# A change to a kernel

A Trainium2 kernel in raw Bass. Each change is traced through the code before it is run; then its result is given, and at the end why.

## The inputs

From the reference program:

~~~python
D_MODEL = 2048
BATCH = 1
SEQ = 256
DEPTH = 1
CHUNK = 64
Q_BLOCK = 128
N_MIXERS = 3
RMS_EPS = 1e-6
SB_HEADS = 16
SB_HEAD_DIM = D_MODEL // SB_HEADS
HG_HEADS = 16
HG_KEY_DIM = D_MODEL // HG_HEADS
HG_VAL_DIM = D_MODEL // HG_HEADS
HG_WIDTH = HG_HEADS * HG_KEY_DIM
MLA_HEADS = 16
MLA_NOPE = 128
MLA_ROPE = 64
MLA_V = 128
MLA_Q_RANK = 768
MLA_KV_RANK = 512
ROPE_THETA = 10000.0
D_FF = 4 * D_MODEL
MIX_WIDTH = D_MODEL
POOL_WIDTH = MIX_WIDTH // 2
POOL_WINDOWS = (2, 4, 8, 16)
POOL_GROUPS = len(POOL_WINDOWS)
POOL_GROUP_DIM = POOL_WIDTH // POOL_GROUPS
NSA_HEADS = 16
NSA_HEAD_DIM = (MIX_WIDTH - POOL_WIDTH) // NSA_HEADS
NSA_KV_GROUPS = 4
NSA_Q_PER_KV = NSA_HEADS // NSA_KV_GROUPS
KV_WIDTH = NSA_KV_GROUPS * NSA_HEAD_DIM
N_BRANCH = 3
CMP_BLOCK = 32
CMP_STRIDE = 16
CMP_HIDDEN = 256
SEL_BLOCK = 64
N_SEL = 8
WINDOW = 512
FORCE_SCORE = 1e4
IN_SPLITS = (POOL_WIDTH, NSA_HEADS * NSA_HEAD_DIM) + (KV_WIDTH,) * 6 + (NSA_HEADS * N_BRANCH,)
REL_BUCKETS = 32
def setup_inputs(seed=0):
    out = dict(first_inputs(seed))
    for name, value in second_inputs(seed + 1).items():
        if name != "x":
            out[name + "_2"] = value
    return out
def setup_inputs(seed=0):
    import zlib
    import numpy as np
    out = dict(_drawn_inputs(seed))
    spreads = {}
    factors = {'mix_norm_w_2': 2.977,
     'q_norm_w_2': 8.0,
     'k_norm_w_2': 8.0,
     'cmp_k_pos_2': 5.661,
     'cmp_k_b1_2': 35.467,
     'cmp_v_b1_2': 64.0,
     'pool_scale_2': 8.637,
     'ffn_norm_w_2': 16.879,
     'ple_norm_w_2': 64.0,
     'rel_bias_2': 2.975,
     'cmp_v_pos_2': 8.0}
    for name, (base, spread) in spreads.items():
        noise = np.random.default_rng([zlib.crc32(name.encode()), seed]).standard_normal(out[name].shape)
        drawn = base * np.exp(spread * noise) if base else spread * noise
        out[name] = __import__('jax').numpy.asarray(drawn.astype(out[name].dtype))
    for name, factor in factors.items():
        out[name] = (out[name] * factor).astype(out[name].dtype)
    return out
~~~

## The kernel

This version passes the check below. Parts that the changes do not touch are left out, as marked.

~~~python
from contextlib import ExitStack
import numpy as np
import concourse.bass as bass
from concourse import mybir
P = 128
F32 = mybir.dt.float32
U32 = mybir.dt.uint32
ALU = mybir.AluOpType
ACT = mybir.ActivationFunctionType
AX_X = mybir.AxisListType.X
S = 256
D = 2048
MT = S // P
KC = D // P
# ... lines 15 to 20 left out
TRI_W = 384
D_FF = 8192
G, R, DK = 4, 4, 64
CMP_L, CMP_S, CMP_H = 32, 16, 256
NCMP = S // CMP_S - CMP_L // CMP_S + 1
CPAD = 16
POOL_W = 1024
WIN_REST = 48
PH, NK, TOPK = 8, 128, 16
# ... lines 30 to 84 left out
def build(nc, a, out, line_dram):
    with ExitStack() as ctx:
        def sem(name):
            return ctx.enter_context(nc.semaphore(name))
        placed = [(nc.sbuf_base + 63) // 64 * 64]
        def place(name, cols, dt=F32, offset=None):
            at_ = placed[0] if offset is None else offset
            if offset is None:
                placed[0] += (4 * cols + 31) // 32 * 32
            t = nc.alloc_sbuf_tensor_at(name, [P, cols], dt, offset=at_)
            return t, at_
        F32R = mybir.dt.float32r
        raw, raw_at = place("raw", 4 * 2048)
        wh, wh_at = place("wh", 4 * 1024, F32R)
# ... lines 99 to 106 stand in the diff
        hTh, _ = place("hTh", 32 * S, F32R, offset=big_at)
        hTl, _ = place("hTl", 32 * S, F32R, offset=big_at + 4 * 32 * S)
        x_res, _ = place("x_res", MT * D)
        tmp, tmp_at = place("tmp", MT * D)
        tmp_r, _ = place("tmp_r", MT * D, F32R, offset=tmp_at)
        gbc, _ = place("gbc", D)
        cst, _ = place("cst", 4 * P + TRI_W + TOPK)
        gT = place("gT", 124)[0]
        rbc = place("rbc", S)[0]
        ss = place("ss", MT * NT)[0]
        ms = place("ms", MT)[0]
        rt = place("rt", MT)[0]
        rstd = place("rstd", MT)[0]
        ss_y = place("ss_y", MT * NT)[0]
        rsq1 = place("rsq1", MT)[0]
        rfin = place("rfin", MT)[0]
        rmix = place("rmix", MT)[0]
        relb = place("relb", 16)[0]
        qnw = place("qnw", DK)[0]
        knw = place("knw", DK)[0]
        psc, b1c, posT = gT[:, 80:88], gT[:, 88:92], gT[:, 92:124]
        gates = place("gates", MT * WIN_REST)[0]
        nrm = place("nrm", 3 * 64)[0]
        idx = gbc[:, 0:MT * SLOTS].bitcast(U32)
        gts = gbc[:, MT * SLOTS:2 * MT * SLOTS]
        idxc = place("idxc", GROUPS * EG, U32)[0]
        hcur = place("hcur", GROUPS * EG)[0]
        hgel = place("hgel", GROUPS * EG)[0]
        wcur = place("wcur", GROUPS * EG)[0]
        banks = [ctx.enter_context(nc.psum_tensor(f"bank{b}", [P, 512], F32)) for b in range(8)]
        ident, tri, ones, flip = (cst[:, n * P:(n + 1) * P] for n in range(4))
        neg = cst[:, 4 * P:4 * P + TRI_W]
        iota16 = cst[:, 4 * P + TRI_W:]
        def v3(t, o, x, y):
            return t[:, o:o + x * y].rearrange("p (x y) -> p x y", x=x)
        raw_half = [v3(raw, h * 1024, 2, 512) for h in range(8)]
        whv = [v3(wh, s * 1024, 2, 512) for s in range(4)]
        whf = [v3(wh[:, :].bitcast(F32), s * 1024, 2, 512) for s in range(4)]
        wlv = [v3(wl, s * 1024, 2, 512) for s in range(4)]
        Ahf = v3(Ah[:, :].bitcast(F32), 0, KC, S)
        hThf = hTh[:, :].bitcast(F32)
        xr = v3(x_res, 0, MT, D)
# ... lines 149 to 154 stand in the diff
        O_ = (v3(hTl, 1024, KC, S), v3(tmp_r, 0, KC, S))
        hTlf = hTl[:, :].bitcast(F32)
        U = v3(big, 0, MT, POOL_W)
        qn = big[:, 2048:4096].rearrange("p (m j r l d) -> p m j r l d", m=MT, j=2, r=R, l=2)
        qn3 = v3(big, 2048, MT * 16, DK)
        qTa = v3(big, 4096, 8, S)
        kvc = v3(big, 6144, MT, 512)
        kn = big[:, 7168:8192].rearrange("p (b m c) -> p b m c", b=2, m=MT)
        kn3 = v3(big, 7168, 16, DK)
        vn = big[:, 8192:9216].rearrange("p (b m c) -> p b m c", b=2, m=MT)
# ... lines 165 to 209 left out
        plew = v3(big, 0, 2, D)
        pin = v3(big, 4096, MT, 256)
        pT = v3(big, 4608, 2, S)
        sg = [[big[:, 5120 + (n * 2 + m) * 512:5120 + (n * 2 + m + 1) * 512] for m in range(MT)] for n in range(2)]
        w_landed = [sem(f"w_landed{s}") for s in range(4)]
        hi_done = sem("hi_done")
        split_done = sem("split_done")
        parts_used = sem("parts_used")
        a_hi = sem("a_hi")
        o_hi = sem("o_hi")
# ... lines 220 to 225 stand in the diff
        aux_evac = [sem(f"aux_evac{b}") for b in range(4)]
        cst_landed = sem("cst_landed")
        gain_landed = sem("gain_landed")
        x_landed = [sem(f"x_landed{n}") for n in range(NT)]
        diag_made = sem("diag_made")
        rbc_summed = sem("rbc_summed")
        rbc_ready = sem("rbc_ready")
        small_landed = sem("small_landed")
        gbc_landed = sem("gbc_landed")
        oh_landed = sem("oh_landed")
# ... lines 236 to 287 left out
        def aux(k):
            return banks[4 + k % 4]
# ... lines 290 to 294 left out
        def wait_acc_evac(eng, n, more=0):
            eng.wait_ge(acc_evac[n % 2], 2 * (n // 2) + 4 + more)
        block = ctx.enter_context(nc.Block())
        @block.sync
        def _(sp):
            def unit(j, q, dst, src, wait=True, d=0):
                if wait:
                    sp.wait_ge(split_done, 8 * j + 2 * q + 2 + d * 8)
# ... lines 303 to 308 left out
            for n in range(NT):
                cols = slice(n * 512, n * 512 + 512)
# ... lines 311 to 316 left out
            for half, (j1, j2) in enumerate(((J_W1, J_W2), (J_W1B, J_W2B))):
                for n in range(8):
                    job(j1 + n, a["mlp_w1"], half * 4096 + n * 512)
                for n in range(NT):
                    for kq in range(2):
                        job(j2 + 2 * n + kq, a["mlp_w2"], n * 512, k0=32 * half + 16 * kq)
# ... lines 323 to 344 left out
            sp.wait_ge(parts_used, used(J_WIN + 7))
# ... lines 346 to 357 left out
            sp.wait_ge(parts_used, used(J_WOUT))
# ... lines 359 to 378 left out
        def _(act):
# ... lines 380 to 396 left out
            def tile_squares(n, dst, junk=None):
                cols = slice(n * 512, n * 512 + 512)
                squares(xr, cols, lambda m: dst[:, m * NT + n:m * NT + n + 1],
                        [tm[:, m, cols] for m in range(MT)] if junk is None else junk)
# ... lines 401 to 403 left out
            def conv(j, hq, d=0, width=512):
                act.wait_ge(w_landed[hq // 2], landed(j, hq // 2, d))
                act.wait_ge(parts_used, 8 * j + hq + 1 + d * 8)
                nc.scalar.copy(whv[hq % 4][:, :, 0:width], raw_half[hq][:, :, 0:width]).then_inc(hi_done, 1)
# ... lines 408 to 410 left out
            def second(j, d=0, width=512, between=None, at=4):
                for hq in range(4, 8):
                    conv(j, hq, d, width)
                    if hq == at and between is not None:
                        between()
            def take_tile(name, gain, n):
                for c in range(4 * n, 4 * n + 4):
                    k = X[name] + c // 2
                    act.wait_ge(aux_done, k + 1)
                    nc.scalar.activation(Ah_v[:, c, :], aux(k)[:, (c % 2) * S:(c % 2 + 1) * S], ACT.Copy,
                                         scale=gT[:, 16 * gain + c:16 * gain + c + 1]).then_inc(a_hi, 1)
            def take_transposed(k0, gain):
                for c in range(KC):
                    act.wait_ge(aux_done, k0 + c // 2 + 1)
                    nc.scalar.activation(Ah_v[:, c, :], aux(k0 + c // 2)[:, (c % 2) * S:(c % 2 + 1) * S], ACT.Copy,
# ... lines 426 to 446 left out
            def outputs_hi(g):
                for h in range(4):
                    k = X["sb"] + 12 * g + 8 + h
                    act.wait_ge(aux_done, k + 1)
                    nc.scalar.copy(O_[0][:, 4 * g + h, :], aux(k)[:, 0:S]).then_inc(o_hi, 1)
# ... lines 452 to 458 left out
            def values_evac(g):
                va = A_QKV + 3 * g + 2
                act.wait_ge(parts_used, used(J_QKV + 3 * g + 2))
                for m in range(MT):
                    nc.scalar.activation(V[:, m, :], banks[2 * (va % 2) + m][:, :], ACT.Copy, scale=rstd[:, m:m + 1]
                                         ).then_inc(acc_evac[va % 2], 1)
# ... lines 465 to 490 left out
                    take_tile("norm1", 1, n - 1)
                first(J_WO + n + 1)
                wait_acc_evac(act, A_WO + n)
                tile_squares(n, ss, spare[n])
            act.sem_inc(h_ready, 2)
            for half, (j1, j2, a1, a2) in enumerate(((J_W1, J_W2, A_W1, A_W2), (J_W1B, J_W2B, A_W1B, A_W2B))):
                for n in range(8):
                    second(j1 + n, between=(lambda: take_tile("norm1", 1, 3)) if half + n == 0 else None, at=5)
                    first(j1 + n + 1)
# ... lines 500 to 508 stand in the diff
                    for kq in range(2):
                        second(j2 + 2 * n + kq)
                        if half and n and kq == 0:
                            take_tile("norm2", 2, n - 1)
                        first(j2 + 2 * n + kq + 1)
                    if half:
                        wait_acc_evac(act, a2 + n)
                        tile_squares(n, ss)
                        act.wait_ge(x2_ready, 2 * n + 2)
# ... lines 518 to 520 left out
            for n in range(8):
# ... lines 522 to 529 left out
                act.wait_ge(parts_used, used(J_WIN + n))
                ps = [banks[2 * (n % 2) + m] for m in range(MT)]
                for m in range(MT):
                    if n < 2:
                        scaled_copy(U[:, m, n * 512:n * 512 + 512], ps[m][:, :], m).then_inc(acc_evac[n % 2], 1)
                    elif n < 4:
# ... lines 536 to 538 left out
                        q_raw.then_inc(acc_evac[n % 2], 1)
                    elif n == 4:
                        scaled_copy(kvc[:, m, :].rearrange("p (g v d) -> p v g d", g=G, v=2),
                                    ps[m][:, :].rearrange("p (v g d) -> p v g d", v=2, g=G), m).then_inc(acc_evac[n % 2], 1)
                    elif n < 7:
                        scaled_copy(kn[:, n - 5, m, :], ps[m][:, 0:256], m)
                        scaled_copy(vn[:, n - 5, m, :], ps[m][:, 256:512], m).then_inc(acc_evac[n % 2], 1)
                    else:
                        nc.scalar.activation(gates[:, m * WIN_REST:(m + 1) * WIN_REST], ps[m][:, 0:WIN_REST],
                                             ACT.Sigmoid, scale=rmix[:, m:m + 1]).then_inc(acc_evac[n % 2], 1)
# ... lines 549 to 552 left out
            for c in range(8):
                k = X["pool"] + c // 2
                act.wait_ge(aux_done, k + 1)
                nc.scalar.activation(Ah_v[:, c, :], aux(k)[:, (c % 2) * S:(c % 2 + 1) * S], ACT.Copy,
# ... lines 557 to 579 left out
            def take_turned(u):
# ... lines 581 to 584 left out
                nc.scalar.copy(pA[u % 4][:, 0:n, :], banks[4 + turn_use(u) % 2][:, 0:n * P].rearrange(
                    "p (n s) -> p n s", n=n)).then_inc(p_ready, 1)
            def out_hi(g):
                act.wait_ge(turned, out_turn_use(g) + 1)
                nc.scalar.copy(Ah_v[:, 8 + 2 * g:10 + 2 * g, :], banks[4 + out_turn_use(g) % 2][:, :].rearrange(
# ... lines 590 to 592 left out
            for s in range(40):
                if s < 32:
                    exps(s)
                if s == 1:
                    act.wait_ge(co_done, 2)
                    for n in range(2):
                        nc.scalar.copy(ob[:, 0, n * 512:n * 512 + 512], banks[n][:, :]).then_inc(co_taken[0], 1)
# ... lines 600 to 618 left out
            def take_scores(j, homes):
                for m in range(MT):
                    k = X["psc"] + 2 * j + m
                    act.wait_ge(aux_done, k + 1)
                    nc.scalar.copy(homes[m], aux(k)[:, :].rearrange("p (h k) -> p h k", h=4)).then_inc(aux_evac[k % 4], 1)
            for j in range(4):
# ... lines 625 to 636 left out
                act.wait_ge(parts_used, used(J_WQ + j))
                for b in range(2):
                    nc.scalar.copy(qp[j % 2][:, 2 * b:2 * b + 2, :], banks[2 * (j % 2) + b][:, :].rearrange(
                        "p (f s) -> p f s", f=2)).then_inc(acc_evac[j % 2], 1)
            nc.scalar.copy(eacc[:, 3072:4096], big[:, 5120:6144]).then_inc(scm_moved, 1)
            for m in range(MT):
                nc.scalar.copy(scr[1 + m][0], scm2[m]).then_inc(scm_moved, 1)
# ... lines 644 to 671 left out
            for n in range(NT):
# ... lines 673 to 675 left out
                act.wait_ge(parts_used, used(J_GATE + n))
                if n >= 2:
                    act.wait_ge(out_ready, 2 * (n - 1))
                for m in range(MT):
                    nc.scalar.activation(sg[n % 2][m], banks[2 * (n % 2) + m][:, :], ACT.Sigmoid
                                         ).then_inc(acc_evac[n % 2], 1)
        @block.vector
        def _(dve):
# ... lines 684 to 689 left out
            def rms(n, squares):
                dve.wait_ge(sq_done, squares)
                link(V_.tensor_reduce(ms[:, :], v3(ss, 0, MT, NT), AX_X, ALU.add))
                V_.tensor_scalar(ms[:, :], ms[:, :], 1.0 / D, EPS, ALU.mult, ALU.add).then_inc(ms_ready, 1)
                dve.wait_ge(rt_ready, n + 1)
                link(V_.reciprocal(rstd[:, :], rt[:, :]))
            def scale_rows():
                for m in range(MT):
                    V_.tensor_scalar(tm[:, m, :], xr[:, m, :], rstd[:, m:m + 1], None, ALU.mult).then_inc(scaled, 1)
            def take_transposed(k0, gain, h0):
                for c in range(KC):
                    if c % 2 == 0:
                        dve.wait_ge(a_hi, h0 + c + 2)
                    lo = V_.scalar_tensor_tensor(Al_v[:, c, :], aux(k0 + c // 2)[:, (c % 2) * S:(c % 2 + 1) * S],
                                                 gT[:, 16 * gain + c:16 * gain + c + 1], Ahf[:, c, :],
                                                 ALU.mult, ALU.subtract)
                    if c % 2:
                        lo.then_inc(aux_evac[(k0 + c // 2) % 4], 1)
            def conv(j, hq, d=0, width=512):
                split_jobs = j - (j > J_CMP)
                dve.wait_ge(hi_done, 8 * split_jobs + hq + 1 + d * 8)
                V_.tensor_tensor(wlv[hq % 4][:, :, 0:width], raw_half[hq][:, :, 0:width], whf[hq % 4][:, :, 0:width],
                                 ALU.subtract).then_inc(split_done, 1)
# ... lines 713 to 715 left out
            def second(j, d=0, width=512, between=None, at=4):
                for hq in range(4, 8):
                    conv(j, hq, d, width)
                    if hq == at and between is not None:
                        between()
            def take_tile(name, gain, h0, n):
                for c in range(4 * n, 4 * n + 4):
# ... lines 723 to 725 left out
                    lo = V_.scalar_tensor_tensor(Al_v[:, c, :], aux(k)[:, (c % 2) * S:(c % 2 + 1) * S],
                                                 gT[:, 16 * gain + c:16 * gain + c + 1], Ahf[:, c, :],
                                                 ALU.mult, ALU.subtract)
                    if c % 2:
                        lo.then_inc(aux_evac[k % 4], 1)
            def add_tile(end, a_index, n):
                dve.wait_ge(parts_used, end)
                cols = slice(n * 512, n * 512 + 512)
                for m in range(MT):
                    V_.tensor_tensor(xr[:, m, cols], xr[:, m, cols], banks[2 * (a_index % 2) + m][:, :], ALU.add
                                     ).then_inc(acc_evac[a_index % 2], 1)
            def add_scaled_tile(end, a_index, n, scale):
                dve.wait_ge(parts_used, end)
                cols = slice(n * 512, n * 512 + 512)
                for m in range(MT):
                    V_.scalar_tensor_tensor(xr[:, m, cols], banks[2 * (a_index % 2) + m][:, :], scale[:, m:m + 1],
                                            xr[:, m, cols], ALU.mult, ALU.add).then_inc(acc_evac[a_index % 2], 1)
            def add_to_scaled_tile(end, a_index, n, scale):
                dve.wait_ge(parts_used, end)
                cols = slice(n * 512, n * 512 + 512)
                for m in range(MT):
                    V_.scalar_tensor_tensor(xr[:, m, cols], xr[:, m, cols], scale[:, m:m + 1],
                                            banks[2 * (a_index % 2) + m][:, :], ALU.mult, ALU.add
                                            ).then_inc(acc_evac[a_index % 2], 1)
# ... lines 750 to 760 left out
            def row_factors():
                rms(0, 8)
                for m in range(MT):
                    V_.tensor_scalar(big[:, 2048 + m * P:2048 + (m + 1) * P], ident, rstd[:, m:m + 1], None, ALU.mult
                                     ).then_inc(diag_made, 1)
                dve.wait_ge(rbc_summed, 1)
                V_.tensor_copy(rbc[:, :], banks[4][:, 0:S]).then_inc(rbc_ready, 1)
# ... lines 768 to 774 left out
            def take_outputs(g):
                for h in range(4):
                    k = X["sb"] + 12 * g + 8 + h
                    dve.wait_ge(o_hi, 4 * g + h + 1)
                    at_ = slice((4 * g + h) * S, (4 * g + h + 1) * S)
                    hi = slice(1024 + (4 * g + h) * S, 1024 + (4 * g + h + 1) * S)
                    V_.tensor_tensor(tmp_r[:, at_], aux(k)[:, 0:S], hTlf[:, hi], ALU.subtract).then_inc(aux_evac[k % 4], 1)
            def masked_logits(g):
                for h in range(4):
                    k = X["sb"] + 12 * g + h
                    dve.wait_ge(aux_done, k + 1)
                    V_.tensor_tensor(zm[:, h, :], aux(k)[:, 0:TRI_W], neg, ALU.add).then_inc(aux_evac[k % 4], 1)
            for g in range(SB_GROUPS):
# ... lines 788 to 798 left out
                dve.wait_ge(parts_used, used(jq))
                for b in range(2):
                    V_.scalar_tensor_tensor(qT[:, 2 * b:2 * b + 2, :], banks[2 * (qa % 2) + b][:, :].rearrange(
                        "p (h s) -> p h s", h=2), SB_SCALE, rows, ALU.mult, ALU.mult).then_inc(acc_evac[qa % 2], 1)
                second(jq + 1)
                first(jq + 2)
                dve.wait_ge(parts_used, used(jq + 1))
                for b in range(2):
                    V_.tensor_tensor(kT[:, 2 * b:2 * b + 2, :], banks[2 * (ka % 2) + b][:, :].rearrange(
                        "p (h s) -> p h s", h=2), rows, ALU.mult).then_inc(acc_evac[ka % 2], 1)
                second(jq + 2, between=lambda: masked_logits(g), at=5)
                dve.wait_ge(soft_ready, 3 * g + 3)
                V_.scalar_tensor_tensor(sp, zm, 0.0, ee, ALU.max, ALU.add).then_inc(sp_ready, 1)
                first(jq + 3)
            log_weights(3)
            for n in range(NT):
                second(J_WO + n)
                if n == 0:
                    take_outputs(3)
                else:
                    take_tile("norm1", 1, H_NORM1, n - 1)
                first(J_WO + n + 1)
                add_tile(used(J_WO + n), A_WO + n, n)
            for half, (j1, j2, a1, a2) in enumerate(((J_W1, J_W2, A_W1, A_W2), (J_W1B, J_W2B, A_W1B, A_W2B))):
# ... lines 823 to 831 stand in the diff
                        link(V_.tensor_scalar(rsq1[:, :], rsq1[:, :], 1.0 / D, EPS, ALU.mult, ALU.add))
                        link(V_.reciprocal(rsq1[:, :], rsq1[:, :]))
                    dve.wait_ge(h_hi, 8 * half + n + 1)
                    cols = slice(n * 1024, n * 1024 + 1024)
                    V_.tensor_tensor(hTl[:, cols], h, hThf[:, cols], ALU.subtract).then_inc(h_ready, 1)
                for n in range(NT):
                    for kq in range(2):
                        second(j2 + 2 * n + kq)
                        if half and n and kq == 0:
                            take_tile("norm2", 2, H_NORM2, n - 1)
                        first(j2 + 2 * n + kq + 1)
                    add_scaled_tile(used(j2 + 2 * n + 1), a2 + n, n, rsq1)
                    if half:
# ... lines 845 to 847 left out
                        cols = slice(n * 512, n * 512 + 512)
                        for m in range(MT):
                            V_.tensor_tensor(xr[:, m, cols], xr[:, m, cols], gbc[:, cols], ALU.mult).then_inc(x2_ready, 1)
            def final_and_mix_norms():
                dve.wait_ge(sq_done, 30)
                link(V_.tensor_reduce(ms[:, :], v3(ss, 0, MT, NT), AX_X, ALU.add))
                V_.tensor_scalar(ms[:, :], ms[:, :], 1.0 / D, EPS, ALU.mult, ALU.add).then_inc(ms_ready, 1)
# ... lines 855 to 857 left out
                link(V_.tensor_reduce(ms[:, :], v3(ss_y, 0, MT, NT), AX_X, ALU.add))
                link(V_.tensor_tensor(ms[:, :], ms[:, :], rfin[:, :], ALU.mult))
                link(V_.tensor_tensor(ms[:, :], ms[:, :], rfin[:, :], ALU.mult))
                V_.tensor_scalar(ms[:, :], ms[:, :], 1.0 / D, EPS, ALU.mult, ALU.add).then_inc(ms_ready, 1)
                dve.wait_ge(rt_ready, 3)
                link(V_.reciprocal(rmix[:, :], rt[:, :]))
                V_.tensor_tensor(rmix[:, :], rmix[:, :], rfin[:, :], ALU.mult).then_inc(rmix_ready, 1)
# ... lines 865 to 882 left out
            def head_norm(t3, heads, at_, sq, n):
                link(V_.tensor_tensor(sq, t3, t3, ALU.mult))
                link(V_.tensor_reduce(nrm[:, at_:at_ + heads], sq, AX_X, ALU.add))
                V_.tensor_scalar(nrm[:, at_:at_ + heads], nrm[:, at_:at_ + heads], 1.0 / DK, EPS, ALU.mult, ALU.add
# ... lines 887 to 893 left out
            link(V_.tensor_tensor(qn3, qn3, r.broadcast_to((P, 32, DK)), ALU.mult))
            V_.scalar_tensor_tensor(qn3, qn3, DK ** -0.5, qnw[:, :].unsqueeze(1).broadcast_to((P, 32, DK)),
                                    ALU.mult, ALU.mult).then_inc(qk_norm, 1)
# ... lines 897 to 899 left out
            link(V_.tensor_tensor(kn3, kn3, r.broadcast_to((P, 16, DK)), ALU.mult))
            V_.tensor_tensor(kn3, kn3, knw[:, :].unsqueeze(1).broadcast_to((P, 16, DK)), ALU.mult
# ... lines 902 to 914 left out
            for g in range(G):
                for half in range(2):
                    src = cT[:, g, 16 * half:16 * half + 16 * NCMP].rearrange("p (c l) -> p c l", l=16)
                    last = V_.tensor_tensor(flat[:, 16 * half:16 * half + 16, g, 0:NCMP].rearrange("p l c -> p c l"), src,
                                            posT[:, 16 * half:16 * half + 16].unsqueeze(1).broadcast_to((P, NCMP, 16)),
                                            ALU.add)
# ... lines 921 to 926 left out
            for g in range(4):
# ... lines 928 to 930 left out
                for c in range(2 * g, 2 * g + 2):
                    lo = V_.scalar_tensor_tensor(Al_v[:, c, :], aux(k)[:, (c % 2) * S:(c % 2 + 1) * S], psc[:, c:c + 1],
                                                 Ahf[:, c, :], ALU.mult, ALU.subtract)
# ... lines 934 to 940 left out
            link(V_.tensor_tensor(kc2[:, 1, :], kc2[:, 0, :], kc2[:, 0, :], ALU.mult))
            link(V_.tensor_reduce(nrm[:, 48:49], kc2[:, 1, :], AX_X, ALU.add))
            V_.tensor_scalar(nrm[:, 48:49], nrm[:, 48:49], 1.0 / DK, EPS, ALU.mult, ALU.add).then_inc(head_ms, 1)
            dve.wait_ge(head_rt, 3)
            link(V_.reciprocal(nrm[:, 176:177], nrm[:, 112:113]))
            link(V_.scalar_tensor_tensor(kc2[:, 0, :], kc2[:, 0, :], nrm[:, 176:177], knw[:, :], ALU.mult, ALU.mult))
# ... lines 947 to 951 left out
            for l in range(2):
                k = X["csc"] + l
                dve.wait_ge(aux_done, k + 1)
                for q in range(MT):
                    off = 255 - P * q - (P - 1) + CMP_L - 1
                    for j in range(2):
                        bias = TB[:, (2 * j + l) * R:(2 * j + l) * R + R, off:off + CMP_S * (NCMP - 1) + 1:CMP_S]
                        pv = aux(k)[:, q * P:(q + 1) * P].rearrange("p (r j c) -> p r j c", r=R, j=2)
                        last = V_.tensor_tensor(csc[:, l, q, :, j, 0:NCMP], pv[:, :, j, 0:NCMP], bias, ALU.add)
# ... lines 961 to 969 left out
            link(V_.tensor_tensor(cex3, cex3, mask, ALU.mult))
            link(V_.tensor_reduce(nrm[:, 32:64], cex3, AX_X, ALU.add))
# ... lines 972 to 975 left out
            for l in range(2):
                for q in range(MT):
                    last = V_.tensor_tensor(rc[:, l, q, :, :].rearrange("p r j -> p j r"),
                                            rc[:, l, q, :, :].rearrange("p r j -> p j r"),
                                            gv[:, q, :, l, :, 0], ALU.mult)
# ... lines 981 to 983 left out
            for l in range(2):
                for q in range(MT):
                    for j in range(2):
                        last = V_.tensor_tensor(Pc[:, q, :, 2 * j + l, 0:CPAD], cexv[:, l, q, :, j, :],
                                                rc[:, l, q, :, j].unsqueeze(2).broadcast_to((P, R, CPAD)), ALU.mult)
# ... lines 989 to 998 left out
            def logits(u):
# ... lines 1000 to 1004 left out
                for b in range(2):
                    last = V_.tensor_tensor_reduce(
                        out=sA[u % 4][:, b, 0:w], in0=banks[6 + u % 2][:, b * S:b * S + w], in1=TB[:, 4 * g + r, S - w:S],
                        scale=-1.0, scalar=3e38, op0=ALU.add, op1=ALU.min,
                        accum_out=nrm[:, 2 * (u % 4) + b:2 * (u % 4) + b + 1])
                last.then_inc(s_ready, 1)
            def group_out(gq):
# ... lines 1012 to 1018 left out
                link(V_.tensor_tensor(c2, c2, gate, ALU.mult))
                dve.wait_ge(pv_done, 4 * gq + 4)
                link(V_.tensor_tensor(ot, banks[2 + gq % 2][:, :].rearrange("p (n d) -> p n d", n=8),
                                      c.unsqueeze(2).broadcast_to((P, 8, DK)), ALU.mult))
# ... lines 1023 to 1032 left out
            for s in range(40):
# ... lines 1034 to 1038 left out
                if s == 1:
                    dve.wait_ge(co_done, 4)
                    for n in range(2):
                        V_.tensor_copy(ob[:, 1, n * 512:n * 512 + 512], banks[2 + n][:, :]).then_inc(co_taken[1], 1)
# ... lines 1043 to 1098 left out
            def pair_keys(part, op, arg, res, oh):
# ... lines 1100 to 1105 left out
                for h in range(HH):
                    last = V_.tensor_tensor(oh4[:, h], oh4[:, h], f4[:, h, part, :].unsqueeze(1).broadcast_to(
                        (P, TOPK, TOPK)), ALU.mult)
                link(last)
                link(V_.tensor_reduce(res, oh, AX_X, ALU.add))
            def expert_numbers(m, hh):
                at_ = m * SLOTS + hh * SH
                V_.scalar_tensor_tensor(idx[:, at_:at_ + SH], i1, float(NK), i2, ALU.mult, ALU.add).then_inc(idx_ready, 1)
# ... lines 1114 to 1116 left out
            def expert_weights(m, hh):
                dve.wait_ge(best_exp, 2 * m + hh + 1)
                link(V_.tensor_reduce(bs[:, HH:2 * HH], bv, AX_X, ALU.add))
                link(V_.reciprocal(bs[:, 2 * HH:3 * HH], bs[:, HH:2 * HH]))
                at_ = m * SLOTS + hh * SH
                link(V_.tensor_tensor(gts[:, at_:at_ + SH].rearrange("p (h k) -> p h k", h=HH), bv,
                                      bs[:, 2 * HH:3 * HH].unsqueeze(2).broadcast_to((P, HH, TOPK)), ALU.mult))
# ... lines 1124 to 1136 left out
            for m in range(MT):
                link(V_.tensor_tensor(xn[:, m, :], xr[:, m, :], gbc[:, :], ALU.mult))
# ... lines 1139 to 1185 left out
            def dots(m, i, g):
                dve.wait_ge(u_landed[g], 16 * EG * (m * per + 1) + i * (16 * EG))
                for b in range(EG):
                    V_.tensor_tensor_reduce(out=ubuf[g][b], in0=ubuf[g][b], in1=xn[:, m, :], scale=1.0,
                                            scalar=0.0, op0=ALU.mult, op1=ALU.add,
                                            accum_out=hcur[:, g * EG + b:g * EG + b + 1]).then_inc(dots_done[g], 1)
            def weights(m, i, g):
                dve.wait_ge(gelu_done[g], m * per + 1 + i)
                V_.tensor_tensor(wcur[:, g * EG:(g + 1) * EG], hgel[:, g * EG:(g + 1) * EG],
                                 gts[:, bass.ds(i * (GROUPS * EG) + (m * SLOTS + g * EG), EG)], ALU.mult
# ... lines 1196 to 1198 left out
                for b in range(EG):
                    V_.tensor_scalar(diag[g][b], ident, wcur[:, g * EG + b:g * EG + b + 1], None, ALU.mult
                                     ).then_inc(diag_ready[g], 1)
            for m in range(MT):
# ... lines 1203 to 1223 left out
                for n in range(NT):
                    last = V_.tensor_copy(xr[:, m, n * 512:n * 512 + 512], banks[4 * m + n][:, :])
# ... lines 1226 to 1233 left out
            for n in range(NT):
# ... lines 1235 to 1238 left out
                for m in range(MT):
# ... lines 1240 to 1242 left out
                    V_.tensor_tensor(s, s, aux(k)[:, :], ALU.mult).then_inc(aux_evac[k % 4], 1)
                    wait_aux_evac(dve, k)
                    V_.tensor_tensor(xr[:, m, n * 512:n * 512 + 512], xr[:, m, n * 512:n * 512 + 512], s, ALU.add
                                     ).then_inc(out_ready, 1)
        @block.tensor
        def _(pe):
            def acc_free(n, more):
                pe.wait_ge(acc_evac[n % 2], 2 * (n // 2) + 2 + more)
            def rows_job(j, n, x=None, width=512, first=True, last=True, k0=0, jd=0, am=0,
                         before=None):
                xh, xl = A_ if x is None else x
                if first:
                    acc_free(n, am)
                for hq in range(8):
                    s = hq % 4
                    if before is not None:
                        before(hq)
                    pe.wait_ge(split_done, 8 * j + hq + 9 + jd * 8)
                    for c in range(2):
                        kc = k0 + 2 * hq + c
                        for m in range(MT):
                            o = banks[2 * (n % 2) + m][:, 0:width]
                            ms_ = slice(m * P, (m + 1) * P)
                            nc.tensor.matmul(o, xh[:, kc, ms_], whv[s][:, c, 0:width],
                                             start=first and hq == 0 and c == 0, stop=False)
                            nc.tensor.matmul(o, xh[:, kc, ms_], wlv[s][:, c, 0:width], start=False, stop=False)
                            mm = nc.tensor.matmul(o, xl[:, kc, ms_], whv[s][:, c, 0:width], start=False,
                                                  stop=last and hq == 7 and c == 1)
                    mm.then_inc(parts_used, 1)
            def cols_job(j, n, jd=0, am=0, before=None):
                acc_free(n, am)
                xh, xl = A_
                for hq in range(8):
                    s = hq % 4
                    if before is not None:
                        before(hq)
                    pe.wait_ge(split_done, 8 * j + hq + 9 + jd * 8)
                    for c in range(2):
                        kc = 2 * hq + c
                        for b in range(4):
                            o = banks[2 * (n % 2) + b // 2][:, (b % 2) * S:(b % 2 + 1) * S]
                            bs_ = slice(b * P, (b + 1) * P)
                            nc.tensor.matmul(o, whv[s][:, c, bs_], xh[:, kc, :], start=kc == 0 and b % 2 == 0,
                                             stop=False, skip_group_check=True)
                            nc.tensor.matmul(o, whv[s][:, c, bs_], xl[:, kc, :], start=False, stop=False,
                                             skip_group_check=True)
# ... lines 1289 to 1294 stand in the diff
                mm.then_inc(aux_done, 1)
            def turn_stream(k0, norm):
                pe.wait_ge(scaled, 2 * (norm + 1))
                for u in range(8):
                    wait_aux_free(pe, k0 + u)
                    turn(k0 + u, [((2 * c + m) * P, tm[:, m, (2 * u + c) * P:(2 * u + c + 1) * P])
                                  for c in range(2) for m in range(MT)])
                wait_aux_evac(pe, k0 + 7)
            def turn_tile(name, n):
                for u in range(2 * n, 2 * n + 2):
# ... lines 1305 to 1308 left out
            for pair in acc_evac:
                pe.sem_inc(pair, 2)
            pe.sem_inc(parts_used, 4)
# ... lines 1312 to 1317 left out
            def row_factors():
                pe.wait_ge(diag_made, 2)
                nc.tensor.matmul(banks[4][:, 0:S], ones, big[:, 2048:2048 + S], start=True, stop=True).then_inc(rbc_summed, 1)
# ... lines 1321 to 1346 left out
            for g in range(SB_GROUPS):
# ... lines 1348 to 1358 left out
                cols_job(J_QKV + n, A_QKV + n, before=in_q_job)
                cols_job(J_QKV + n + 1, A_QKV + n + 1)
                rows_job(J_QKV + n + 2, A_QKV + n + 2, before=in_v_job)
                sb_suffix(g)
            for n in range(NT):
                def before(hq):
                    if n == 0 and hq == 0:
                        wait_aux_evac(pe, X["sb"] + 35)
                    if n == 0 and hq == 3:
                        sb_values(3)
                    if n == 0 and hq == 6:
                        wait_aux_evac(pe, X["sb"] + 47)
                    if n and hq == 4:
                        wait_acc_evac(pe, A_WO + n - 1)
                        turn_tile("norm1", n - 1)
                rows_job(J_WO + n, A_WO + n, x=O_, before=before)
            for half, (j1, j2, a1, a2) in enumerate(((J_W1, J_W2, A_W1, A_W2), (J_W1B, J_W2B, A_W1B, A_W2B))):
                for n in range(8):
                    def before(hq):
                        if half + n == 0:
                            if hq == 2:
# ... lines 1380 to 1386 stand in the diff
                            if n == 0:
                                pe.wait_ge(h_ready, 2 + 8 * half + (16 * kq + 2 * hq) // 4 + 1)
                            if half and n and kq == 0 and hq == 4:
                                pe.wait_ge(x2_ready, 2 * n)
                                turn_tile("norm2", n - 1)
                        rows_job(j2 + 2 * n + kq, a2 + n, x=H_, k0=16 * kq, first=kq == 0, last=kq == 1, before=before)
            def flips(piece):
                pe.wait_ge(xp_landed[piece % 2], 16 * (piece // 2 + 1))
                for f in range(3):
# ... lines 1396 to 1399 left out
            for n in range(8):
                def before(hq):
                    if n == 0:
                        if hq == 2:
                            pe.wait_ge(x2_ready, 8)
                            turn_tile("norm2", 3)
                        wait_aux_evac(pe, X["norm2"] + hq)
                rows_job(J_WIN + n, A_WIN + n, width=512 if n < 7 else WIN_REST, before=before)
# ... lines 1408 to 1437 left out
            for u in range(4):
                k = X["mixed"] + u
                wait_aux_free(pe, k)
                for c in range(2):
# ... lines 1442 to 1444 left out
                    mm = nc.tensor.matmul(aux(k)[:, c * S + P:(c + 1) * S], U[:, 1, cb * P:(cb + 1) * P],
                                          band[:, u, S:TRI_W], start=False, stop=True)
                mm.then_inc(aux_done, 1)
            wait_aux_evac(pe, X["mixed"] + 3)
            for g in range(4):
                k = X["pool"] + g
                wait_aux_free(pe, k)
                for d in range(2):
                    for c in range(2):
                        mm = nc.tensor.matmul(aux(k)[:, d * S:(d + 1) * S], poolw[:, 2 * g + c, d * P:(d + 1) * P],
                                              mixT[:, 2 * g + c, :], start=c == 0, stop=c == 1)
                mm.then_inc(aux_done, 1)
# ... lines 1457 to 1462 left out
            for h in range(2):
                for l in range(CMP_L):
                    for v in range(2):
                        rows = slice(v * DK, (v + 1) * DK)
                        w1 = v3(raw, (l // 8) * 2048, 8, CMP_H)[rows, l % 8, h * P:(h + 1) * P]
                        mm = nc.tensor.matmul(aux(X["hid"] + v)[:, h * P:(h + 1) * P], w1, tmp[rows, l * P:(l + 1) * P],
                                              start=l == 0, stop=l == CMP_L - 1)
                        if h == 1 and l == CMP_L - 1:
                            mm.then_inc(aux_done, 1)
            wait_aux_evac(pe, X["hid"] + 1)
            pe.sem_inc(split_done, 8)
            pe.sem_inc(parts_used, 8)
            k = X["cmp"]
            wait_aux_free(pe, k)
            for v in range(2):
                for h in range(2):
                    mm = nc.tensor.matmul(aux(k)[:, v * DK:(v + 1) * DK], hc[:, v, h, :], w2c[v][:, h, :],
                                          start=h == 0, stop=h == 1)
            mm.then_inc(aux_done, 1)
# ... lines 1482 to 1487 left out
            for n in range(MT * R * 2):
                q, r, j = n // (2 * R), n // 2 % R, n % 2
                o = q * P + (2 * r + j) * CPAD
                for l in range(2):
                    rows = slice(l * DK, (l + 1) * DK)
                    mm = nc.tensor.matmul(aux(X["csc"] + l)[:, o:o + CPAD], qTa[rows, 4 * j + r, q * P:(q + 1) * P],
                                          kcT[rows, 32 * (2 * j + l):32 * (2 * j + l) + CPAD], start=True, stop=True)
                    if n == MT * R * 2 - 1:
                        mm.then_inc(aux_done, 1)
# ... lines 1497 to 1501 left out
            def att_logits(u):
                g, q, r, gq = att_unit(u)
                rows = slice((g % 2) * DK, (g % 2 + 1) * DK)
# ... lines 1505 to 1507 left out
                for b in range(2):
                    mm = nc.tensor.matmul(banks[6 + u % 2][:, b * S:b * S + w], qTa[rows, R * (g // 2) + r, q * P:(q + 1) * P],
                                          kTn[rows, b, g // 2, 0:w], start=True, stop=True)
                mm.then_inc(lg_done, 1)
            def compressed_out():
                for q in range(MT):
                    for n in range(2):
                        for h in range(8):
                            g, r = 2 * n + h // R, h % R
                            mm = nc.tensor.matmul(banks[2 * q + n][:, h * DK:(h + 1) * DK], PcT[:, R * q + r, :],
                                                  Vcm[:, g, :], start=True, stop=True)
                        mm.then_inc(co_done, 1)
# ... lines 1520 to 1529 left out
            def att_turn(u):
# ... lines 1531 to 1534 left out
                for b in range(2):
                    for k in range(q + 1):
                        n = b * (q + 1) + k
                        mm = nc.tensor.transpose(banks[4 + t % 2][:, n * P:(n + 1) * P], sA[u % 4][:, b, k * P:(k + 1) * P],
                                                 ident)
                mm.then_inc(turned, 1)
            def out_turn(g):
# ... lines 1542 to 1544 left out
                for c in range(2):
                    for m in range(MT):
                        n = 2 * c + m
                        mm = nc.tensor.transpose(banks[4 + t % 2][:, n * P:(n + 1) * P],
                                                 ob[:, m, (2 * g + c) * P:(2 * g + c + 1) * P], ident)
                mm.then_inc(turned, 1)
            def att_values(u):
# ... lines 1552 to 1557 left out
                for b in range(2):
                    o = banks[2 + gq % 2][:, b * S + r * DK:b * S + (r + 1) * DK]
                    for k in range(q + 1):
                        mm = nc.tensor.matmul(o, pA[u % 4][:, b * (q + 1) + k, :], vn[:, b, k, g * DK:(g + 1) * DK],
                                              start=k == 0, stop=k == q)
                mm.then_inc(pv_done, 1)
            def wout_part(w):
                j, hq, s = J_WOUT + w // 8, w % 8, w % 4
                half, n = w // 16, w // 4 % 4
                a_index = A_WOUT + (2 * n if half == 0 else 8 + n)
                if s == 0:
                    acc_free(a_index, 0)
                    if w == 0:
                        pe.wait_ge(co_taken[0], 2)
                if half:
                    pe.wait_ge(o_split, s + 1)
                pe.wait_ge(split_done, 8 * j + hq + 9)
                for c in range(2):
                    kc = 8 * half + 2 * s + c
                    for m in range(MT):
# ... lines 1578 to 1581 left out
                        mm = nc.tensor.matmul(o, Al_v[:, kc, ms_], whv[s][:, c, :], start=False, stop=s == 3 and c == 1)
                mm.then_inc(parts_used, 1)
# ... lines 1584 to 1600 left out
            pe.sem_inc(acc_evac[1], 8)
# ... lines 1602 to 1607 left out
            def key_scores(j):
                wait_acc_evac(pe, A_WQ + j)
                for m in range(MT):
                    k = X["psc"] + 2 * j + m
                    wait_aux_free(pe, k)
                    for f in range(4):
                        mm = nc.tensor.matmul(aux(k)[:, f * P:(f + 1) * P], qp[j % 2][:, f, m * P:(m + 1) * P],
                                              skT[:, 4 * j + f, :], start=True, stop=True)
                    mm.then_inc(aux_done, 1)
            for j in range(4):
                def before(hq):
                    if j == 0:
                        if hq in (1, 2):
                            wait_acc_evac(pe, A_WOUT + 9 + hq)
                            turn_tile("norm3", hq + 1)
                        wait_aux_evac(pe, X["norm3"] + hq)
                        if hq == 4:
                            pe.wait_ge(sk_landed, 16)
                            for u in range(4):
                                wait_aux_free(pe, X["skt"] + u)
                                turn(X["skt"] + u, [(n * P, sk[:, 4 * u + n, :]) for n in range(4)])
                    elif hq == 2:
                        if j == 1:
                            wait_aux_evac(pe, X["skt"] + 3)
                        key_scores(j - 1)
                cols_job(J_WQ + j, A_WQ + j, before=before)
            key_scores(3)
            def sum_rows(m, i, last=False):
                for g in range(GROUPS):
                    pe.wait_ge(v_landed[g], 16 * EG * (m * per + 1) + i * (16 * EG))
                    for b in range(EG):
                        pe.wait_ge(diag_ready[g], EG * m * per + b + 1 + i * EG)
                        for n in range(NT):
                            mm = nc.tensor.matmul(banks[4 * m + n][:, :], diag[g][b], vbuf[g][b][:, n * 512:n * 512 + 512],
                                                  start=False, stop=last and g == GROUPS - 1 and b == EG - 1)
                        mm.then_inc(v_done[g], 1)
# ... lines 1644 to 1658 left out
            for n in range(NT):
                rows_job(J_GATE + n, A_GATE + n)
                for m in range(MT):
                    k = X["pp"] + 2 * n + m
                    wait_aux_free(pe, k)
                    for c in range(2):
                        mm = nc.tensor.matmul(aux(k)[:, :], pT[:, c, m * P:(m + 1) * P], plew[:, c, n * 512:n * 512 + 512],
                                              start=c == 0, stop=c == 1)
                    mm.then_inc(aux_done, 1)
        @block.gpsimd
        def _(pool):
            nc.gpsimd.memset(idxc[:, :], 0).then_inc(split_done, 8)
# ... lines 1671 to 1674 left out
            pool.wait_ge(parts_used, used(J_WQ + 3))
            per = SLOTS // (GROUPS * EG)
            for g in range(GROUPS):
                pool.sem_inc(v_done[g], EG)
# ... lines 1679 to 1751 left out
~~~

## The check

Each version is built for the chip and then run in the instruction-level simulator with its race detector on. The run must end, and the outputs must be finite and agree with the reference within bounds. A version can fail by a data race, a semaphore race, a deadlock, NaN or inf, wrong values, a read of memory that it has not written, or a refusal by the build. The simulator fills memory that was never written with NaN and refuses most reads of bytes that still belong to an earlier tile. The race detector takes semaphore waits and drains, with what follows from them, as order. Queue order serves between TensorE's matmuls and transposes, except in the row-tile case below; on another engine it does not order a compute instruction's write after an earlier compute instruction's read, whatever the distance. It also counts as data races, when nothing orders them, two engines on one PSUM bank and 32-partition quadrant, reads included; two matmuls from different row tiles of one tiling mode into one bank and quadrant; and two Pool instructions in which different Q7 cores both read or both write the same 16 partitions, the cores being counted from each operand's start partition. A wait on an engine's compute instruction covers its earlier compute instructions. Most reads of SBUF or PSUM bytes last written under another tensor's name are refused, padding included.

## Change 1, to the kernel above

~~~diff
--- before.py
+++ after.py
@@ -99,8 +99,9 @@
         wl, _ = place("wl", 4 * 1024, F32R)
         vrows, _ = place("vrows", 16384, offset=raw_at)
         mrows, _ = place("mrows", 8192, offset=wh_at)
-        Ah, ah_at = place("Ah", KC * S, F32R)
-        Al, al_at = place("Al", KC * S, F32R)
+        AhAl, ah_at = place("AhAl", 2 * KC * S, F32R)
+        al_at = ah_at + 4 * KC * S
+        Ah, Al = AhAl[:, 0:KC * S], AhAl[:, KC * S:2 * KC * S]
         eacc, _ = place("eacc", MT * D, offset=ah_at)
         best, _ = place("best", KC * S, offset=al_at)
         big, big_at = place("big", 16384)
@@ -149,6 +150,7 @@
         tm = v3(tmp, 0, MT, D)
         Ah_v, Al_v = v3(Ah, 0, KC, S), v3(Al, 0, KC, S)
         A_ = (Ah_v, Al_v)
+        A_pair = AhAl[:, :].rearrange("p (t k s) -> p k t s", t=2, k=KC)
         H_ = (v3(hTh, 0, 32, S), v3(hTl, 0, 32, S))
         qT, kT, V = v3(big, 0, 4, S), v3(big, 1024, 4, S), v3(big, 2048, MT, 512)
         zm, ee, sp, at = (v3(big, 3072 + n * 1536, 4, TRI_W) for n in range(4))
@@ -220,6 +222,8 @@
         rmix_ready = sem("rmix_ready")
         misc_landed = sem("misc_landed")
         h_squared = sem("h_squared")
+        half_out = sem("half_out")
+        sums_made = sem("sums_made")
         h_hi = sem("h_hi")
         acc_evac = [sem("acc_evac0"), sem("acc_evac1")]
         aux_done = sem("aux_done")
@@ -500,9 +504,8 @@
                     act.wait_ge(parts_used, used(j1 + n))
                     act.wait_ge(h_ready, 8 * half + n + 1)
                     z = tmp[:, n % 2 * 1024:n % 2 * 1024 + 1024]
-                    for b in range(2):
-                        nc.scalar.activation(z[:, b * 512:b * 512 + 512], banks[2 * (n % 2) + b][:, :], ACT.Relu
-                                             ).then_inc(acc_evac[n % 2], 1)
+                    for b in range(4):
+                        nc.scalar.copy(z[:, b * S:(b + 1) * S], banks[4 * (n % 2) + b][:, S:2 * S]).then_inc(half_out, 1)
                     act.wait_ge(h_squared, 8 * half + n + 1)
                     nc.scalar.copy(hTh[:, n * 1024:n * 1024 + 1024], z).then_inc(h_hi, 1)
                 for n in range(NT):
@@ -823,9 +826,14 @@
                 for n in range(8):
                     second(j1 + n, between=(lambda: take_tile("norm1", 1, H_NORM1, 3)) if half + n == 0 else None, at=5)
                     first(j1 + n + 1)
-                    wait_acc_evac(dve, a1 + n)
                     h = tmp[:, n % 2 * 1024:n % 2 * 1024 + 1024]
-                    V_.tensor_tensor(h, h, h, ALU.mult).then_inc(h_squared, 1)
+                    for b in range(4):
+                        dve.wait_ge(half_out, 4 * (8 * half + n) + b + 1)
+                        V_.tensor_tensor(h[:, b * S:(b + 1) * S], h[:, b * S:(b + 1) * S], banks[4 * (n % 2) + b][:, 0:S],
+                                         ALU.add).then_inc(sums_made, 1)
+                    dve.wait_ge(sums_made, 4 * (8 * half + n + 1))
+                    dve.sem_inc(acc_evac[n % 2], 2)
+                    V_.scalar_tensor_tensor(h, h, 0.0, h, ALU.max, ALU.mult).then_inc(h_squared, 1)
                     if half + n == 0:
                         dve.wait_ge(sq_done, 16)
                         link(V_.tensor_reduce(rsq1[:, :], v3(ss, 0, MT, NT), AX_X, ALU.add))
@@ -1289,6 +1297,23 @@
                             mm = nc.tensor.matmul(o, wlv[s][:, c, bs_], xh[:, kc, :], start=False, stop=kc == KC - 1,
                                                   skip_group_check=True)
                     mm.then_inc(parts_used, 1)
+            def wide_job(j, n, before=None):
+                acc_free(n, 0)
+                for hq in range(8):
+                    s = hq % 4
+                    if before is not None:
+                        before(hq)
+                    pe.wait_ge(split_done, 8 * j + hq + 9)
+                    for c in range(2):
+                        kc = 2 * hq + c
+                        for b in range(4):
+                            o = banks[4 * (n % 2) + b]
+                            bs_ = slice(b * P, (b + 1) * P)
+                            nc.tensor.matmul(o[:, :].rearrange("p (t s) -> p t s", t=2), whv[s][:, c, bs_], A_pair[:, kc],
+                                             start=kc == 0, stop=False, skip_group_check=True)
+                            mm = nc.tensor.matmul(o[:, 0:S], wlv[s][:, c, bs_], Ah_v[:, kc, :], start=False,
+                                                  stop=kc == KC - 1, skip_group_check=True)
+                    mm.then_inc(parts_used, 1)
             def turn(k, pairs):
                 for n, (col, src) in enumerate(pairs):
                     mm = nc.tensor.transpose(aux(k)[:, col:col + P], src, ident)
@@ -1380,7 +1405,9 @@
                                 wait_acc_evac(pe, A_WO + 3)
                                 turn_tile("norm1", 3)
                             wait_aux_evac(pe, X["norm1"] + hq)
-                    cols_job(j1 + n, a1 + n, before=before)
+                    if n == 0:
+                        acc_free(a1 + 1, 0)
+                    wide_job(j1 + n, a1 + n, before=before)
                 for n in range(NT):
                     for kq in range(2):
                         def before(hq):
~~~

### Trace

1. The diff, hunk by hunk.
- Hunk 1: `Ah` and `Al` become the two halves of one tensor `AhAl` of 8192 F32R columns; `al_at = ah_at + 16384` bytes; `eacc` and `best` keep their offsets.
- Hunk 2: new view `A_pair`, shape [128, k=16, t=2, s=256].
- Hunk 3: new semaphores `half_out`, `sums_made`.
- Hunk 4: ScalarE drops two Relu evacuations of `banks[2*(n%2)+b]` with their `acc_evac` increments; four copies of `banks[4*(n%2)+b][:, 256:512]` into `z` increment `half_out`.
- Hunk 5: VectorE drops `wait_acc_evac(dve, a1+n)`; it adds columns 0:256 of the same banks into `h`, waits on `sums_made`, adds 2 to `acc_evac[n%2]`, then computes max(h,0)*h.
- Hunk 6: `wide_job` on TensorE, four whole banks per job.
- Hunk 7: `wide_job` replaces `cols_job` for the W1 jobs; at n == 0, `acc_free(a1+1, 0)` comes first.

2. Placement. Two tensors of 4096 columns took 2 × 16384 bytes; one of 8192 takes 32768, at the same address. `Ah_v`, `Al_v` and `Ahf` are now slices of `AhAl`, so writes and reads share that name. `A_pair[:, kc]` is first read in job W1+0, after `take_tile("norm1")` wrote both halves.

3. Operands. `A_pair[:, kc]` is [128, 2, 256] with steps 4096 and 1, inside the 8192-element row. The output is 512 fp32 columns, one bank. The Trainium skill, page "PSUM — Partial Sum Buffer", caps a matmul output at one bank and lets a VectorE instruction take one PSUM tensor input; the add has `h` in SBUF and one bank, which fits. Both SBUF inputs of the square start at partition 0.

4. Arithmetic. At kc = 0 `start=True` covers all 512 columns. Columns 0:256 collect wh·xh + wl·xh, columns 256:512 collect wh·xl: the three products of `cols_job`. The old layout put block b at `z[:, b*256:(b+1)*256]`; the new copy does too. max(h,0)*h equals relu(h)². Values agree.

5. `half_out`, `sums_made`, `acc_evac`. Trip half 0, n 0: waits 1..4, then `sums_made` ≥ 4. Half 0, n 5: waits 21..24, then 24. Half 1, n 7: waits 61..64, then 64. Copy b completes before add b touches bank b, and ScalarE is by then on a different bank, so no two engines share one. `z` reuse: `act.wait_ge(h_ready, 8*half+n+1)` with the preset 2 means the subtract of trip n−2 is done. `acc_evac[n%2]` still gains 2 per job, only after all four adds complete. `a1` must be even, since the old code used `banks[2*(n%2)+b]` and `acc_evac[n%2]` against `a1+n`.

6. Banks 0–3 at job W1+0. `acc_free(a1)` and `acc_free(a1+1)` cover WO+2 (banks 0–1) and WO+3 (banks 2–3). Can the early wait deadlock? VectorE runs `add_tile(used(J_WO+3), ...)` after `first(J_WO+4)`, and neither needs anything from W1+0. It closes. For half 1 the same two waits cover W2 tiles 2 and 3.

7. Banks 4–7 against `aux`. `aux(k)` is `banks[4 + k % 4]`. In W1+0, `turn_tile("norm1", 3)` writes aux banks at hq 2, and `wait_aux_evac(pe, X["norm1"]+hq)` runs for hq 0..7. All eight norm1 aux tiles are therefore evacuated before W1+1 writes banks 4–7. Within the W1 loop, job n waits `acc_free(a1+n)` on job n−2, same parity, same four banks. Closed.

8. From W1+7 to the next aux use. W1B+7 writes banks 4–7; the first `turn_tile("norm2", 0)` sits in `rows_job` at n = 1, kq 0, hq 4, after `acc_free(a2+1)`, which waits for W1B+7's increment on `acc_evac[1]`. That increment follows `sums_made` ≥ 64, which follows the copies. Closed. In half 0 no aux use is printed between the loops.

9. W2's first jobs, banks. `rows_job(..., a2+n)` uses `banks[2*(n%2)+m]`. Tile n = 0 writes banks 0–1 after `acc_free(a2)`: W1+6's evacuation, which covered banks 0–3. Tile n = 1 writes banks 2–3, last read for W1+6, ordered by the earlier wait on TensorE's queue. Tile 1's `acc_free(a2+1)` is then merely extra. Closed.

10. W2 tile 3 to W1B. W1B+0 writes banks 0–3 behind both waits of step 6; W1B+1 writes banks 4–7, last read for W1+7, ordered by `acc_free(a2+1)` in half 0. Closed.

11. Removed waits. `wait_acc_evac(dve, a1+n)` ordered the square after ScalarE's writes of `z`; `half_out` now does it per block. The square reads the adds' results behind `dve.wait_ge(sums_made, ...)`, so the same-engine read-after-write is covered. Did the dropped wait carry more? It followed ScalarE's waits on `parts_used` and `h_ready`; `half_out` follows the same two. `act.wait_ge(h_squared, ...)` still precedes the `hTh` copy.

12. Other users of `tmp`. At half 0, n 0, `z` is `tmp[:, 0:1024]`; the copies stand where the Relu stood, behind identical waits. `tile_squares(n, ss)` later writes `tm` junk after `wait_acc_evac(act, a2+n)`, which follows VectorE's whole W1 loop.

13. Semaphore race on `acc_evac`? The increment is now one step of 2 by VectorE's sequencer. For parity 0 at W1+0: the prior value came from `add_tile` of WO+2, completed before TensorE passed `acc_free(a1)`, which precedes the matmuls, copies and adds. The next increments after the W1 loop: `add_scaled_tile` for W2 tile 0 waits `parts_used` of a job behind the one that waited on W1+6's increment. Each threshold is met by one increment only. ScalarE's `wait_acc_evac(act, A_WO+3)` precedes its copies for W1+1, so it is ordered before the next increment of `acc_evac[1]`. TensorE's `wait_acc_evac(pe, A_WO+3)` at hq 2 has the threshold `acc_free(a1+1)` already met.

14. Deadlock in steady state. VectorE does `first(j+1)` before waiting on `half_out`; ScalarE does its `first(j+1)` before `parts_used ≥ used(j)`, as before. For its banks, TensorE job n+1 needs only job n−1's evacuation. No cycle. The bodies of `first`, `used` and `wait_aux_free` are left out.

15. Names. `eacc` starts at `ah_at` with 4096 columns and `best` at `al_at`; both alias the same bytes as before. Their uses are mostly left out; a later write through `Ah_v`/`Al_v` precedes each printed matmul read and re-establishes `AhAl`. Whether the builder accepts a three-dimensional F32R moving operand with a [2,256] output, the Trainium skill does not say.

16. Weighing. No fault follows from the printed lines. The riskiest new access is W1+1's write to banks 4–7, shared with `aux`, closed by `wait_aux_evac(pe, X["norm1"] + hq)` at hq 7; next is `turn_tile("norm2", 0)`, closed by `acc_free(a2+1)`. The residual risk is a build refusal of the paired operand. The forecast is a pass.

Verdict before the run: it passes the check (chance of passing: 77 in 100).

### Result

The version passed the check. It also gave the right result on a Trainium2 chip.

## Why change 1 passed

A near version read memory that it had not written, or went out of bounds:

~~~text
RuntimeError: Attempt to read data for sbuf tensor AhAl_56 (id: 13) accessed memory that's potentially conflicting with
  - Ah_54 (line 94, 
~~~

From that version to this one:

~~~diff
--- before.py
+++ after.py
@@ -100,7 +100,7 @@
         vrows, _ = place("vrows", 16384, offset=raw_at)
         mrows, _ = place("mrows", 8192, offset=wh_at)
-        Ah, ah_at = place("Ah", KC * S, F32R)
-        Al, al_at = place("Al", KC * S, F32R)
-        AhAl, _ = place("AhAl", 2 * KC * S, F32R, offset=ah_at)
+        AhAl, ah_at = place("AhAl", 2 * KC * S, F32R)
+        al_at = ah_at + 4 * KC * S
+        Ah, Al = AhAl[:, 0:KC * S], AhAl[:, KC * S:2 * KC * S]
         eacc, _ = place("eacc", MT * D, offset=ah_at)
         best, _ = place("best", KC * S, offset=al_at)
~~~

The easiest place to break was the new operand `A_pair`, which reads both halves through one tensor, `AhAl`. The rule comes from the check's description: most reads of bytes last written under another tensor's name are refused. In this version `Ah, Al = AhAl[:, 0:KC * S], AhAl[:, KC * S:2 * KC * S]` makes both halves slices of `AhAl`. The ScalarE write to `Ah_v[:, c, :]` and the VectorE write to `Al_v[:, c, :]` in `take_tile` therefore carry the name that `wide_job` reads through `A_pair[:, kc]`.

The near version placed `Ah` and `Al` as tensors of their own and laid `AhAl` over them with `offset=ah_at`. `take_tile` then wrote under `Ah` and `Al`. The message names the pair: a read of `AhAl_56` conflicting with `Ah_54`. The instruction is not named; it is likely the first paired matmul of `wide_job`. The addresses are equal in both versions (2 × 16384 bytes against 32768), so the near version's bytes would likely be right on a chip (not run).

The second risk was the use of banks 4–7, shared with `aux`. `wait_aux_evac(pe, X["norm1"] + hq)`, `acc_free(n, 0)` and the `acc_free` of W2's tile 1 order them. The added `acc_free(a1 + 1, 0)` guards banks 2–3, which the first `wide_job` of each half also writes. This version's chip result comes from its own chip run.

The trace in hindsight. Step 2 decided it: "writes and reads share that name" is exactly what the near version lacked. Steps 6 to 10 closed the bank reuse. The result settles the doubt of steps 15 and 16: the builder accepts the [128, 2, 256] F32R moving operand with a 512-column output. Step 5 inferred that `a1` is even without its value printed. Step 7 assumed `turn_tile` writes aux tiles `X["norm1"]+u`, from a left-out body. Steps 6 and 14 rested on the left-out `first` and `used`. Step 15 rested on left-out uses of `eacc` and `best`. Step 16 ranked the aux banks riskiest and did not name the naming risk.

To carry over. When a change reads two neighbouring SBUF buffers through one wider view, check that the writers of both use slices of that same tensor; a tensor placed over them by `offset=` is a different name, and the simulator refuses most such reads.
